# A change to a kernel

A Trainium2 kernel in raw Bass. Each change is traced through the code before it is run; then its result is given, and at the end why.

## The inputs

From the reference program:

~~~python
D_MODEL = 1024
BATCH = 1
SEQ = 256
DEPTH = 1
DA_HEADS = 8
DA_HEAD_DIM = 64
DA_V_DIM = 2 * DA_HEAD_DIM
DA_QK_WIDTH = DA_HEADS * 2 * DA_HEAD_DIM
DA_V_WIDTH = DA_HEADS * DA_V_DIM
DA_Q_BLOCK = 128
SSD_D_INNER = 2 * D_MODEL
SSD_HEAD_DIM = 64
SSD_HEADS = SSD_D_INNER // SSD_HEAD_DIM
SSD_GROUPS = 4
SSD_HEADS_PER_GROUP = SSD_HEADS // SSD_GROUPS
SSD_D_STATE = 128
SSD_BC_WIDTH = SSD_GROUPS * SSD_D_STATE
SSD_XBC_WIDTH = SSD_D_INNER + 2 * SSD_BC_WIDTH
SSD_CONV = 4
SSD_CHUNK = 256
DT_MIN = 0.001
DT_MAX = 0.1
N_BRANCHES = 2
IN_SPLITS = (DA_QK_WIDTH, DA_QK_WIDTH, DA_V_WIDTH, SSD_D_INNER, SSD_XBC_WIDTH, SSD_HEADS, N_BRANCHES * D_MODEL)
IN_WIDTH = sum(IN_SPLITS)
PEER_N_KEYS = 128
PEER_N_EXPERTS = PEER_N_KEYS * PEER_N_KEYS
PEER_HEADS = 8
PEER_TOPK = 16
PEER_QUERY_DIM = 256
PEER_HALF_DIM = PEER_QUERY_DIM // 2
PEER_TOKEN_BLOCK = 512
ALPHA = (2 * DEPTH) ** 0.25
BETA = (8 * DEPTH) ** -0.25
EPS = 1e-5
DEPTH_2 = 2
N_MIXERS = 2
EPS_2 = 1e-6
D_QK = 64
def setup_inputs(seed=0):
    out = dict(first_inputs(seed))
    for name, value in second_inputs(seed + 1).items():
        if name != "x":
            out[name + "_2"] = value
    return out
def setup_inputs(seed=0):
    import zlib
    import numpy as np
    out = dict(_drawn_inputs(seed))
    spreads = {}
    factors = {'b_ada': 3.083,
     'conv_b': 8.0,
     'd_skip': 5.095,
     'ssd_norm_w': 3.871,
     'lambda_q1': 3.062,
     'lambda_k1': 6.973,
     'lambda_q2': 6.687,
     'lambda_k2': 8.0,
     'da_subln_w': 3.752,
     'norm_mix_g_2': 2.744,
     'final_norm_g_2': 2.83,
     'rec_conv_b_2': 3.11,
     'rec_b_a_2': 8.0,
     'rec_b_x_2': 8.0,
     'att_kv_norm_g_2': 8.0}
    for name, (base, spread) in spreads.items():
        noise = np.random.default_rng([zlib.crc32(name.encode()), seed]).standard_normal(out[name].shape)
        drawn = base * np.exp(spread * noise) if base else spread * noise
        out[name] = jnp.asarray(drawn.astype(out[name].dtype))
    for name, factor in factors.items():
        out[name] = (out[name] * factor).astype(out[name].dtype)
    return out
~~~

## The kernel

This version passes the check below. Parts that the changes do not touch are left out, as marked.

~~~python
import math
from contextlib import ExitStack
import concourse.bass as bass
import numpy as np
from concourse import mybir
F32 = mybir.dt.float32
U32 = mybir.dt.uint32
ALU = mybir.AluOpType
ACT = mybir.ActivationFunctionType
AX = mybir.AxisListType
P = 128
TOK = 256
TT = TOK // P
D = 1024
DC = D // P
COLS = 256
SLOTS = 4
TILE = DC * COLS
NEG = -3.0e38
FAR = 1.0e30
HEADS = 8
DA_SCALE = 64 ** -0.5
LAMBDA_INIT = 0.8 - 0.6 * math.exp(0.0)
SSD_HEADS = 32
GROUPS = 4
EPS = 1e-5
EPS_2 = 1e-6
ALPHA = 2.0 ** 0.25
TOPK = 16
EXPERTS = 128 * 128
RG_C = 8.0
H_ATT = 16
H_IDX = 8
ATT_SCALE = 64 ** -0.5
IDX_W_SCALE = (8 ** -0.5) * (64 ** -0.5)
KEEP = 64
BUCKETS = 32
WIDE = P + TOK
STREAM = [("q", 1, 4), ("k", 1, 4), ("v", 1, 4), ("xbc", 1, 12), ("z", 1, 8), ("g", 1, 8),
# ... lines 40 to 43 left out
def _number_tiles():
    tile, colt = 0, 0
    for name, groups, cols in STREAM:
        TILE0[name], COLT0[name] = tile, colt
        tile += groups * cols
        colt += 0 if name == "uk_uv" else cols
    return tile
N_TILES = _number_tiles()
PARAMS = [("b_ada", 48), ("conv_w", 96), ("conv_b", 24), ("ssd_norm_w", 16), ("d_skip", 16), ("subln", 1),
# ... lines 53 to 55 left out
ROWS = [("dt_bias", 32), ("a_log", 32), ("lambda_q1", 64), ("lambda_k1", 64), ("lambda_q2", 64), ("lambda_k2", 64)]
CONSTS = [("ident", P), ("ones", P), ("dist", WIDE), ("triu", TOK), ("iota", TOPK), ("flip", P)]
def offsets(table):
    at, out = 0, {}
    for name, n in table:
        out[name] = (at, at + n)
        at += n
    return out, at
def plan_jobs():
    jobs = ["mod_a"]
    jobs += [("s", 0, 0), ("s", 0, 1)]
    for h in range(HEADS):
        if h == 1:
            jobs.append("dt")
        if h == 4:
            jobs += ["mod_b", "cum0", "cum1"]
        jobs.append(("t", h))
        if h + 1 < HEADS:
            jobs += [("s", h + 1, 0), ("s", h + 1, 1)]
        jobs.append(("o", h))
    jobs += [("yn", h) for h in range(HEADS)]
    jobs += [("xs", i) for i in range(8)] + [("cb", g) for g in range(GROUPS)]
    jobs += [("cr", 0), ("cr", 1)]
    for pair in range(SSD_HEADS // 2):
        if pair + 1 < SSD_HEADS // 2:
            jobs += [("cr", 2 * pair + 2), ("cr", 2 * pair + 3)]
        jobs.append(("y", pair))
    jobs += [("gn", g) for g in range(GROUPS)]
    jobs += ["mean1", "var1"]
    jobs += [("h2", i) for i in range(4)]
    jobs += [("sc", c) for c in range(16)]
    jobs += ["mean2", "var2"]
    jobs += ["rms_mix0"] + [("rg", c) for c in range(8)] + ["rms_mlp0"]
    jobs += ["bv", "rms_mix1", "wi", "rms_c", "ctok"] + [("dot", h) for h in range(H_IDX)]
    jobs += [("ql", h) for h in range(H_ATT)]
    jobs += [("lg", 0), ("lg", 1)]
    for h in range(H_ATT):
        if h + 2 < H_ATT:
            jobs.append(("lg", h + 2))
        jobs += [("pt", h), ("ol", h)]
        if h % 2 == 1:
            jobs.append(("ot", h // 2))
    jobs += ["rms_mlp1", "rms_fin"]
    return {name: n for n, name in enumerate(jobs)}
JOBS = plan_jobs()
def beside_head(h):
    return [("xbc", t) for t in range(3 * h, 3 * h + 3)] if h < 4 else [("z", t) for t in range(2 * h - 8, 2 * h - 6)]
VALUES_BESIDE = [range(0), range(0), range(0), range(0), range(0, 2), range(2, 5), range(5, 8), range(8, 11)]
def program(nc, io):
    PO, NPAR = offsets(PARAMS)
    RO, NROW = offsets(ROWS)
    CO, NCON = offsets(CONSTS)
    ctx = ExitStack()
    with ctx:
        def sb(name, shape, dt=F32):
            return ctx.enter_context(nc.sbuf_tensor(name, shape, dt))
        sems = {}
        def S(name):
            if name not in sems:
                sems[name] = ctx.enter_context(nc.semaphore(name))
            return sems[name]
        ring = sb("ring", [P, SLOTS, TILE])
        X = sb("X", [P, DC, TOK])
        H = sb("H", [P, DC, TOK])
        PROJ = sb("PROJ", [P, 72, TOK])
        V = sb("V", [P, TT, D])
        CONV = sb("CONV", [P, 24, TOK])
        AUX = sb("AUX", [P, 32, TOK])
        SCR = sb("SCR", [P, 3840])
# ... lines 125 to 131 left out
        RS = AUX[:, 31, :]
        PS = ctx.enter_context(nc.psum_tensor("PS", [P, 8, 512], F32))
        def pc(name, i=0, n=1):
            a = PO[name][0] + i
            return par[:, a:a + n]
        def row(name):
            return rows[:, RO[name][0]:RO[name][1]]
        def cst(name, a=0, b=None):
            return con[:, CO[name][0] + a:CO[name][1] if b is None else CO[name][0] + b]
        ident, ones = cst("ident"), cst("ones")
        def flat(ap):
            return ap.rearrange("p a b -> p (a b)")
        def over(ap, n):
            return ap.rearrange("p (o k) -> p o k", o=1).broadcast_to([P, n, ap.shape[1]])
        def each(ap, n):
            return ap.rearrange("p a (b o) -> p a b o", o=1).broadcast_to([P, ap.shape[1], ap.shape[2], n])
        Q, K, Z, XBC, G = (PROJ[:, a:b, :] for a, b in ((0, 8), (8, 16), (16, 32), (32, 56), (56, 72)))
        YA, MIX, YS = PROJ[:, 0:8, :], PROJ[:, 8:16, :], PROJ[:, 32:48, :]
        SC = [[SCR[:, (2 * b + j) * WIDE:(2 * b + j + 1) * WIDE] for j in range(2)] for b in range(2)]
        AM = [SCR[:, (4 + b) * WIDE:(5 + b) * WIDE] for b in range(2)]
        AT = [SCR[:, (6 + b) * WIDE:(7 + b) * WIDE] for b in range(2)]
        AB = [SCR[:, (8 + b) * WIDE:(9 + b) * WIDE] for b in range(2)]
        adaW = AUX[:, :, :].rearrange("p (s k) n -> p s k n", s=SLOTS)
        adaE = PROJ[:, 8:40, :].rearrange("p (s k) n -> p s k n", s=SLOTS)
        def ada_done(i, s):
            return 4 * DC * i + 2 * DC * (s // 2) + 2 * (DC - 1) + s % 2 + 1
        XDT = flat(AUX[:, 0:16, :]).rearrange("p (t n) -> p t n", t=TT)
        CB = flat(AUX[:, 16:22, :]).rearrange("p (g n) -> p g n", g=GROUPS)
        SEG = flat(AUX[:, 22:28, :]).rearrange("p (b n) -> p b n", n=WIDE)
        dt_, dtA, cum, dtx, dty, dtz, arow = (dts[:, i] for i in range(7))
        def bank(job):
            return PS[:, 4 + JOBS[job] % 4, :]
        def wait_made(e, job):
            n = JOBS[job]
            e.wait_ge(S(f"job_made{n % 4}"), n // 4 + 1)
        def made(ins, job):
            ins.then_inc(S(f"job_made{JOBS[job] % 4}"), 1)
        def wait_taken(e, job):
            n = JOBS[job]
            e.wait_ge(S(f"job_taken{n % 4}"), n // 4 + 1)
        def taken(ins, job):
            ins.then_inc(S(f"job_taken{JOBS[job] % 4}"), 1)
        def open_bank(e, job):
            n = JOBS[job]
            if n >= 4:
                e.wait_ge(S(f"job_taken{n % 4}"), n // 4)
            return PS[:, 4 + n % 4, :]
        def colt(name, t):
            return COLT0[name] + t
        def acc(n, c):
            return PS[:, n % 2, c * TOK:(c + 1) * TOK]
        def wait_column(e, name, t, groups=1):
            last = TILE0[name] + t * groups + groups - 1
            e.wait_ge(S(f"tile_used{last % SLOTS}"), last // SLOTS + 1)
        def evacuated(ins, name, t):
            ins.then_inc(S(f"pair_taken{colt(name, t) % 2}"), 1)
        def wait_evacuated(e, name, t):
            n = colt(name, t)
            e.wait_ge(S(f"pair_taken{n % 2}"), 2 * (n // 2 + 1))
# ... lines 191 to 194 left out
            def __init__(self, eng, name):
                self.eng, self.sem, self.n = eng, S(name), 0
            def did(self, ins):
                ins.then_inc(self.sem, 1)
                self.n += 1
            def settle(self):
                self.eng.wait_ge(self.sem, self.n)
        UV = [flat(AUX[:, 8 * i:8 * i + 8, :]) for i in range(4)] + \
             [flat(CONV[:, 8 * i:8 * i + 8, :]) for i in range(3)] + [flat(V[:, :, :])]
        NB = len(UV)
        SPT = HEADS * TOPK
        SLOTS_ALL = TT * SPT
        ND = 4
        H2T = flat(PROJ[:, 0:8, :]).rearrange("p (t n) -> p t n", t=TT)
        QT = PROJ[:, 16:32, :]
        SCO = flat(PROJ[:, 32:48, :]).rearrange("p (t c n) -> p t c n", t=TT, c=16)
        CAND = flat(PROJ[:, 48:64, :]).rearrange("p (t n) -> p t n", t=TT)
        HOT = flat(PROJ[:, 64:66, :]).rearrange("p (j a b) -> p j a b", j=2, a=TOPK)
        TV = SCR[:, 0:512].rearrange("p (t c k) -> p t c k", t=TT, c=16)
        TI = SCR[:, 512:1024].bitcast(U32).rearrange("p (t c k) -> p t c k", t=TT, c=16)
        TIF = SCR[:, 1024:1536].rearrange("p (t c k) -> p t c k", t=TT, c=16)
        TS = SCR[:, 1536:1792].rearrange("p (t h k) -> p t h k", t=TT, h=HEADS)
        TP = SCR[:, 1792:2048].bitcast(U32).rearrange("p (t h k) -> p t h k", t=TT, h=HEADS)
        RANK = SCR[:, 2048:2080].bitcast(U32).rearrange("p (j k) -> p j k", j=2)
        RANKF = SCR[:, 2304:2336].rearrange("p (j k) -> p j k", j=2)
        KEYS = SCR[:, 2816:2848].rearrange("p (j k) -> p j k", j=2)
        EIDX = SCR[:, 3328:3584].bitcast(U32).rearrange("p (t n) -> p t n", t=TT)
        GT = SCR[:, 3584:3840].rearrange("p (t h k) -> p t h k", t=TT, h=HEADS)
        GS_ = small[:, 128:144]
        EPS_COL, EPS2_COL = small[:, 225:226], small[:, 226:227]
        H_GAIN, H_SHIFT, X_GAIN, X_SHIFT = (small[:, a:a + 8] for a in (96, 104, 112, 120))
        DOT = small[:, 176:192]
        GEL = small[:, 192:208]
        W16 = small[:, 208:224]
        PRODS = [flat(PROJ[:, 8 + 4 * i:12 + 4 * i, :]) for i in range(2)]
        DIAG = [PROJ[:, 66 + i // 2, P * (i % 2):P * (i % 2) + P] for i in range(ND)]
        gflat = GT.rearrange("p t h k -> p t (h k)")
        def slot_done(e, n):
            e.wait_ge(S(f"uv_used{n % NB}"), n // NB + 1)
        def y_chunk(t, c):
            return PS[:, (2 if t == 0 else 0) + c // 4, P * (c % 4):P * (c % 4) + P]
        GATE, XR, XCV, RR, II, AA, T1, YR = (PROJ[:, 8 * i:8 * i + 8, :] for i in range(8))
        RGW = flat(CONV[:, 0:16, :]).rearrange("p (g n i m) -> p g n i m", g=2, n=8, i=2)
        HID = PROJ[:, 0:32, :]
        RL = [PROJ[:, 32 + i, :] for i in range(8)]
        SQ2 = PROJ[:, 64:72, :]
        BIAS = flat(CONV[:, :, :]).rearrange("p (h n) -> p h n", h=H_ATT)
        QT2, QI, KI, CR, CN = PROJ[:, 0:8, :], PROJ[:, 8:12, :], PROJ[:, 12, :], PROJ[:, 13, :], PROJ[:, 14, :]
        CTOK = PROJ[:, 15, :].rearrange("p (t c) -> p t c", t=TT)
        QLAT = PROJ[:, 16:32, :]
        w8 = flat(PROJ[:, 32:56, :]).rearrange("p (n k) -> p n k", k=WIDE)
        SCW, TMP, TMP2, MSK = w8[:, 0, :], w8[:, 1, :], w8[:, 2, :], w8[:, 3, :]
        PR = [w8[:, 4 + i, :] for i in range(4)]
        PT = [w8[:, 8 + i, :] for i in range(2)]
        OL = [w8[:, 10 + i, 0:TOK] for i in range(4)]
        OT = PROJ[:, 56:64, :]
        WI = small[:, 0:16].rearrange("p (t h) -> p t h", t=TT)
        BVS = AUX[0:16, 0:2, :].rearrange("p a b -> p (a b)")
        WWI = flat(AUX[:, 2:4, :])[:, 0:64].rearrange("p (k h) -> p k h", k=DC)
        SELH = flat(AUX[:, 4:6, :])[0:BUCKETS, 0:WIDE]
        RELB = flat(AUX[:, 6:8, :])[0:BUCKETS, 0:H_ATT]
        SK = PROJ[:, 70, :].rearrange("p (j k) -> p j k", j=2)
        RGC = small[:, 16:32]
        MX, SM = small[:, 32:64], small[:, 64:96]
        def SQA(h):
            return PROJ[:, 8 + h, :]
        ukuv = ring[:, (TILE0["uk_uv"]) % SLOTS, :]
        UK = ukuv[:, 0:1024].rearrange("p (g c) -> p g c", g=8)
        UVV = ukuv[:, 1024:2048].rearrange("p (h v) -> p h v", h=H_ATT)
# ... lines 264 to 266 left out
            def load(i, s):
                sp.dma_start(ring[:, s, :], io["stream"][SLOTS * i + s]).then_inc(S(f"tile_landed{s}"), 16)
# ... lines 269 to 283 left out
        def _(pe):
            def tile_wait(name, i):
                t = TILE0[name] + i
                pe.wait_ge(S(f"tile_landed{t % SLOTS}"), 16 * (t // SLOTS + 1))
                return ring[:, t % SLOTS, :].rearrange("p (k n) -> p k n", k=DC)
            def tile_done(ins, name, i):
                ins.then_inc(S(f"tile_used{(TILE0[name] + i) % SLOTS}"), 1)
            def project(name, t, src, groups=1, ready=None):
                n = colt(name, t)
                if n >= 2:
                    pe.wait_ge(S(f"pair_taken{n % 2}"), 2 * (n // 2))
                for g in range(groups):
                    w = tile_wait(name, t * groups + g)
                    for c in range(2):
                        for k in range(DC):
                            if ready and c == 0:
                                ready(g * DC + k)
                            mm = pe.matmul(acc(n, c), w[:, k, c * P:(c + 1) * P], src[:, g * DC + k, :],
                                           start=(g == 0 and k == 0 and (c == 0 or groups == 1)),
                                           stop=(g == groups - 1 and k == DC - 1), skip_group_check=groups > 1)
                    tile_done(mm, name, t * groups + g)
            def h_from(i):
                return lambda k: pe.wait_ge(S("h_ready"), i * DC + k + 1)
            def taken_from(name):
                def ready(k):
                    n = colt(name, k // 2)
                    pe.wait_ge(S(f"pair_taken{n % 2}"), 2 * (n // 2) + k % 2 + 1)
                return ready
            def sum_chunks(job, src, n, width=TOK, ready=None):
                o = open_bank(pe, job)
                for k in range(n):
                    if ready:
                        ready(k)
                    mm = pe.matmul(o[:, 0:width], ones, src[:, k, :], start=(k == 0), stop=(k == n - 1))
                made(mm, job)
# ... lines 319 to 338 left out
            def scores(h):
                for j in range(2):
                    o = open_bank(pe, ("s", h, j))
                    q, k = Q[64 * j:64 * j + 64, h, :], K[64 * j:64 * j + 64, h, :]
                    pe.matmul(o[:, 0:P], q[:, 0:P], k[:, 0:P], start=True, stop=True)
                    mm = pe.matmul(o[:, P:WIDE], q[:, P:TOK], k[:, :], start=True, stop=True)
                    made(mm, ("s", h, j))
            def attend_transpose(h):
                o = open_bank(pe, ("t", h))
                pe.wait_ge(S("da_diff"), h + 1)
                a = AM[h % 2]
                pe.transpose(o[:, 0:P], a[:, 0:P], ident)
                pe.transpose(o[:, P:2 * P], a[:, P:2 * P], ident)
                made(pe.transpose(o[:, 2 * P:3 * P], a[:, 2 * P:3 * P], ident), ("t", h))
            def attend(h):
                o = open_bank(pe, ("o", h))
                wait_taken(pe, ("t", h))
                at = AT[h % 2]
                pe.matmul(o[:, 0:TOK], V[:, 0, h * P:(h + 1) * P], at[:, 0:TOK], start=True, stop=False)
                made(pe.matmul(o[:, P:TOK], V[:, 1, h * P:(h + 1) * P], at[:, TOK:WIDE], start=False, stop=True), ("o", h))
# ... lines 359 to 406 left out
            for g in range(GROUPS):
# ... lines 408 to 410 left out
                made(pe.matmul(o[:, TOK:WIDE], b[:, P:TOK], c[:, P:TOK], start=True, stop=True), ("cb", g))
            def cum_row(h):
                o = open_bank(pe, ("cr", h))
                pe.matmul(o[:, 0:TOK], dtA[:, 0, h:h + 1].broadcast_to([P, P]), cst("triu"), start=True, stop=False)
                made(pe.matmul(o[:, P:TOK], dtA[:, 1, h:h + 1].broadcast_to([P, P]), cst("triu", 0, P),
                               start=False, stop=True), ("cr", h))
            cum_row(0)
            cum_row(1)
            project("g", 2, H)
            for pair in range(SSD_HEADS // 2):
                if pair in (2, 4, 6, 8, 10):
                    project("g", 2 + pair // 2, H)
                if pair + 1 < SSD_HEADS // 2:
                    cum_row(2 * pair + 2)
                    cum_row(2 * pair + 3)
                o = open_bank(pe, ("y", pair))
                if pair == 0:
                    for i in (4, 5, 6, 7):
                        wait_taken(pe, ("xs", i))
                for e in range(2):
                    h = 2 * pair + e
                    pe.wait_ge(S("ssd_w"), h + 1)
                    w = SEG[:, h % 4, :]
                    y = o[64 * e:64 * e + 64, :]
                    pe.matmul(y[:, 0:TOK], XDT[:, 0, 64 * h:64 * h + 64], w[:, 0:TOK], start=True, stop=False)
                    mm = pe.matmul(y[:, P:TOK], XDT[:, 1, 64 * h:64 * h + 64], w[:, TOK:WIDE], start=False, stop=True)
                made(mm, ("y", pair))
            pe.wait_ge(S("ya_ready"), 1)
            for t in range(4):
# ... lines 440 to 449 left out
            def key_scores(t):
                if t == 0:
                    pe.wait_ge(S("sk_landed"), 16)
                wait_evacuated(pe, "query", t)
                for c in (2 * t, 2 * t + 1):
                    o = open_bank(pe, ("sc", c))
                    for u in range(TT):
                        mm = pe.matmul(o[:, u * P:(u + 1) * P], QT[:, c, u * P:(u + 1) * P], SK[:, c % 2, :],
                                       start=True, stop=True)
                    made(mm, ("sc", c))
            def weigh_value(n):
                t, k, b = n // SPT, n % SPT, n % NB
                pe.wait_ge(S("diag_ready"), n + 1)
                for c in range(DC):
                    mm = pe.matmul(y_chunk(t, c), UV[b][:, D + c * P:D + (c + 1) * P], DIAG[n % ND],
                                   start=(k == 0 and c % 4 == 0), stop=(k == SPT - 1), skip_group_check=True)
                mm.then_inc(S(f"uv_used{b}"), 1)
            for t in range(8):
# ... lines 468 to 484 left out
            def rms(job, k):
                sum_chunks(job, SQ2, DC, ready=lambda c: pe.wait_ge(S("rms_square"), DC * (k - 1) + c + 1))
            rms("rms_mix0", 1)
            def gate_products(c0):
                pe.wait_ge(S("xcv_sum"), c0 + 4)
                for c in range(c0, c0 + 4):
                    o = open_bank(pe, ("rg", c))
                    n, oc = c // 2, c % 2
                    for g in range(2):
                        for k in range(2):
                            mm = pe.matmul(o[:, g * TOK:(g + 1) * TOK], RGW[:, g, 2 * n + k, oc, :], XCV[:, 2 * n + k, :],
                                           start=(k == 0), stop=(k == 1))
                    made(mm, ("rg", c))
# ... lines 498 to 581 left out
            def logits(h):
                o = open_bank(pe, ("lg", h))
                if h == 0:
                    pe.wait_ge(S("bias_landed"), 32)
                    for i in range(12, 16):
                        wait_taken(pe, ("ql", i))
                pe.matmul(o[:, 0:WIDE], cst("flip"), BIAS[:, h, :], start=True, stop=False)
                pe.matmul(o[:, 0:P], QLAT[:, h, 0:P], CN[:, 0:P], start=False, stop=False)
                made(pe.matmul(o[:, P:WIDE], QLAT[:, h, P:TOK], CN, start=False, stop=True), ("lg", h))
# ... lines 591 to 644 left out
        def _(act):
            st = Steps(act, "act_step")
            def on(*a, **k):
                st.did(act.activation(*a, **k))
            act.dma_start(rows[:, :], io["rows"]).then_inc(S("rows_landed"), 16)
            for s in range(SLOTS):
                act.dma_start(flat(adaW[:, s]), io["ada"][s]).then_inc(S(f"ada_landed{s}"), 16)
            for s in range(SLOTS):
                act.dma_start(flat(adaE[:, s]), io["ada"][SLOTS + s]).then_inc(S(f"ada_early{s}"), 16)
            act.dma_start(wdt[:, :, :], io["wdt"]).then_inc(S("wdt_landed"), 16)
            act.wait_ge(S("params_landed"), 32)
            act.activation(small[:, 240:248], pc("c", 0, 8), ACT.Silu).then_inc(S("c_ready"), 1)
            def ada_load(i):
                for s in range(SLOTS):
                    act.wait_ge(S("ada_tiles"), ada_done(i - 1 if i > 2 else 0, s))
                    act.dma_start(flat(adaW[:, s]), io["ada"][4 * i + s]).then_inc(S(f"ada_landed{s}"), 16)
            ada_load(2)
            act.wait_ge(S("h_ready"), DC)
            act.activation(X[:, :, :], X[:, :, :], ACT.Copy, scale=ALPHA).then_inc(S("x_scaled"), 1)
            act.wait_ge(S("lam_dots"), 2)
            act.activation(small[:, 18:20], small[:, 16:18], ACT.Exp).then_inc(S("lam_exp"), 1)
            def copy_out(name, t, dst):
                n = colt(name, t)
                wait_column(act, name, t)
                for c in range(2):
                    evacuated(act.activation(dst(c), acc(n, c), ACT.Copy), name, t)
# ... lines 671 to 676 left out
            def da_exp(h):
                act.wait_ge(S("da_negmax"), h + 1)
                for j in range(2):
                    for t in range(TT):
                        k = 2 * j + t
                        s = SC[h % 2][j][:, 0:P] if t == 0 else SC[h % 2][j][:, P:WIDE]
                        act.activation(s, s, ACT.Exp, bias=small[:, 8 * (h % 2) + k:8 * (h % 2) + k + 1],
                                       accum_out=small[:, 8 * (h % 2) + 4 + k:8 * (h % 2) + 5 + k]).then_inc(S("da_exp"), 1)
            dest = {"xbc": XBC, "z": Z, "g": G}
            def g_out(t):
                copy_out("g", t, lambda c: G[:, 2 * t + c, :])
            for h in range(HEADS):
# ... lines 689 to 693 left out
                wait_made(act, ("t", h))
                taken(act.activation(AT[h % 2], bank(("t", h))[:, 0:WIDE], ACT.Copy), ("t", h))
                wait_made(act, ("o", h))
                taken(act.activation(YA[:, h, :], bank(("o", h))[:, 0:TOK], ACT.Copy), ("o", h))
                if h == 2:
                    act.wait_ge(S("rows_landed"), 16)
                    on(arow[:, 0, :], row("a_log"), ACT.Exp)
                    act.wait_ge(S("dt_negabs"), 1)
                    on(flat(dty), flat(dtx), ACT.Exp)
                    st.settle()
                    act.activation(flat(dtz), flat(dty), ACT.Ln, bias=1.0).then_inc(S("dt_ln"), 1)
            for h in range(HEADS):
                if h == 0:
                    wait_taken(act, ("o", 7))
                    wait_taken(act, ("o", 6))
                    g_out(0)
                act.activation(SQA(h), YA[:, h, :], ACT.Square).then_inc(S("da_square"), 1)
            for c in range(24):
                act.wait_ge(S("conv_sum"), c + 1)
                act.activation(CONV[:, c, :], CONV[:, c, :], ACT.Silu).then_inc(S("conv_ready"), 1)
            g_out(1)
            act.activation(Z[:, :, :], Z[:, :, :], ACT.Silu).then_inc(S("z_ready"), 1)
            act.wait_ge(S("da_var"), 1)
            act.activation(MIX[:, :, :], MIX[:, :, :], ACT.Sqrt).then_inc(S("da_rstd"), 1)
            g_out(2)
            for h in range(SSD_HEADS):
                if h % 4 == 0 and 4 <= h <= 20:
                    g_out(2 + h // 4)
                wait_taken(act, ("cr", h))
                act.activation(SEG[:, h % 4, :], SEG[:, h % 4, :], ACT.Exp).then_inc(S("decay_ready"), 1)
            for c in range(0, 16, 8):
                act.activation(G[:, c:c + 8, :], G[:, c:c + 8, :], ACT.Sigmoid).then_inc(S("g_ready"), 1)
            for c in range(16):
                act.wait_ge(S("ys_gated"), c + 1)
                act.activation(CONV[:, c, :], YS[:, c, :], ACT.Square).then_inc(S("ys_square"), 1)
            act.wait_ge(S("eps_set"), 1)
            for g in range(GROUPS):
                wait_made(act, ("gn", g))
                taken(act.activation(AUX[:, 28 + g, :], bank(("gn", g))[:, 0:TOK], ACT.Sqrt, scale=1.0 / 512, bias=EPS_COL), ("gn", g))
            def norm_help(k):
                for c in range(DC):
                    if c < DC - 1:
                        act.wait_ge(S("centered"), (DC - 1) * (k - 1) + c + 1)
                    else:
                        wait_taken(act, f"mean{k}")
                    act.activation(PROJ[:, 48 + c, :], H[:, c, :], ACT.Square).then_inc(S("ln_square"), 1)
                wait_made(act, f"var{k}")
                taken(act.activation(RS[:, :], bank(f"var{k}")[:, 0:TOK], ACT.Sqrt, scale=1.0 / D, bias=EPS_COL), f"var{k}")
            norm_help(1)
            act.dma_start(PROJ[:, 70, :], io["sk"]).then_inc(S("sk_landed"), 16)
            for c in range(DC):
                act.wait_ge(S("h_ready"), DC + c + 1)
                act.activation(X[:, c, :], X[:, c, :], ACT.Identity, scale=X_GAIN[:, c:c + 1], bias=X_SHIFT[:, c:c + 1])\
                    .then_inc(S("x_scaled"), 1)
            def score_out(t):
                for c in (2 * t, 2 * t + 1):
                    wait_made(act, ("sc", c))
                    taken(act.activation(SCO[:, :, c, :], bank(("sc", c))[:, 0:TOK].rearrange("p (t n) -> p t n", t=TT),
                                         ACT.Copy), ("sc", c))
            def gate_exp(j):
                t, h = j // HEADS, j % HEADS
                act.wait_ge(S("top_shifted"), j + 1)
                act.activation(GT[:, t, h, :], GT[:, t, h, :], ACT.Exp, accum_out=GS_[:, j:j + 1]).then_inc(S("top_exp"), 1)
            def gelu(n):
                act.wait_ge(S("dot_ready"), n + 1)
                act.activation(GEL[:, n % 16:n % 16 + 1], DOT[:, n % 16:n % 16 + 1], ACT.Gelu).then_inc(S("gelu_ready"), 1)
            def weight(n):
                t, k, col = n // SPT, n % SPT, n % 16
                act.wait_ge(S("gates_ready"), n // TOPK + 1)
                act.wait_ge(S("gelu_ready"), n + 1)
                act.activation(W16[:, col:col + 1], GEL[:, col:col + 1], ACT.Copy, scale=gflat[:, t, k:k + 1])\
                    .then_inc(S("weight_ready"), 1)
                if n >= ND:
                    slot_done(act, n - ND)
                act.wait_ge(S("weight_ready"), n + 1)
                act.activation(DIAG[n % ND], ident, ACT.Copy, scale=W16[:, col:col + 1]).then_inc(S("diag_ready"), 1)
            for t in range(8):
                copy_out("query", t, lambda c: QT[:, 2 * t + c, :])
# ... lines 772 to 790 left out
            for b in range(NB):
                act.wait_ge(S(f"uv_used{b}"), SLOTS_ALL // NB)
            act.dma_start(flat(CONV[:, 0:16, :]), io["rgw"]).then_inc(S("rgw_landed"), 16)
            act.dma_start(WWI[:, :, :], io["wwi"]).then_inc(S("bias_consts_landed"), 16)
            act.dma_start(SELH, io["selh"]).then_inc(S("bias_consts_landed"), 16)
            act.dma_start(RELB, io["relb"]).then_inc(S("bias_consts_landed"), 16)
            norm_help(2)
            def rms_help(job, last=None):
                for c in range(DC):
                    if last:
                        n = colt(last, c // 2)
                        act.wait_ge(S(f"pair_taken{n % 2}"), 2 * (n // 2) + c % 2 + 1)
                    else:
                        act.wait_ge(S("x_ready"), c + 1)
                    act.activation(SQ2[:, c, :], X[:, c, :], ACT.Square).then_inc(S("rms_square"), 1)
                wait_made(act, job)
                taken(act.activation(RS[:, :], bank(job)[:, 0:TOK], ACT.Sqrt, scale=1.0 / D, bias=EPS2_COL), job)
            act.wait_ge(S("lam_negabs"), 1)
            on(RGC[:, 8:16], RGC[:, 0:8], ACT.Exp)
            st.settle()
            act.activation(RGC[:, 0:8], RGC[:, 8:16], ACT.Ln, bias=1.0).then_inc(S("lam_ln"), 1)
            rms_help("rms_mix0")
            def rec_gate_out(t):
                n = colt("rec_in", t)
                wait_column(act, "rec_in", t)
                for c in range(2):
                    evacuated(act.activation(GATE[:, 2 * (t - 4) + c, :], acc(n, c), ACT.Gelu_apprx_tanh), "rec_in", t)
            def sigmoids(c0):
                for c in range(c0, c0 + 4):
                    wait_made(act, ("rg", c))
                    b = bank(("rg", c))
                    on(RR[:, c, :], b[:, 0:TOK], ACT.Sigmoid, bias=pc("rec_b_a", c))
                    taken(act.activation(II[:, c, :], b[:, TOK:2 * TOK], ACT.Sigmoid, bias=pc("rec_b_x", c)), ("rg", c))
# ... lines 824 to 834 left out
            for c in (0, 4):
                act.wait_ge(S("u_square"), c // 4 + 1)
                act.activation(T1[:, c:c + 4, :], T1[:, c:c + 4, :], ACT.Sqrt, scale=-1.0).then_inc(S("u_root"), 1)
            rec_gate_out(7)
            rms_help("rms_mlp0", "rec_out")
            def mlp(layer):
                up = f"up{layer}"
                n0, t0 = COLT0[up], TILE0[up]
                with act.Fori(0, 4) as i:
                    for s in range(4):
                        act.wait_ge(S(f"tile_used{(t0 + s) % SLOTS}"), (t0 + s) // SLOTS + 1 + i)
                        for c in range(2):
                            act.wait_ge(S("hidden"), 32 * layer + 1 + i * 8)
                            act.activation(RL[2 * s + c], acc(n0 + s, c), ACT.Relu)\
                                .then_inc(S(f"pair_taken{(n0 + s) % 2}"), 1)
# ... lines 850 to 860 left out
            def att_q_out(t):
                copy_out("att_in", t, lambda c: QT2[:, 2 * (t - 3) + c, :])
# ... lines 863 to 877 left out
            def att_exp(h):
                act.wait_ge(S("lg_negmax"), h + 1)
                for t in range(TT):
                    p = PR[h % 4][:, 0:P] if t == 0 else PR[h % 4][:, P:WIDE]
                    k = 2 * (h % 4) + t
                    act.activation(p, p, ACT.Exp, bias=MX[:, k:k + 1], accum_out=SM[:, k:k + 1]).then_inc(S("lg_exp"), 1)
            att_exp(0)
            for h in range(H_ATT):
# ... lines 886 to 898 left out
        def _(dve):
# ... lines 900 to 990 left out
            for h in range(HEADS):
                da_scores(h)
                if h == 0:
                    dve.wait_ge(S("lam_exp"), 1)
                    did(dve.scalar_tensor_tensor(small[:, 20:21], small[:, 19:20], -LAMBDA_INIT, small[:, 18:19],
                                                 ALU.add, ALU.subtract))
                    settle()
                if h == 1:
                    dve.wait_ge(S("rows_landed"), 16)
                    wait_made(dve, "dt")
                    taken(dve.tensor_tensor(dt_[:, :, :], bank("dt")[:, 0:64].rearrange("p (t n) -> p t n", t=TT),
                                            over(row("dt_bias"), TT), ALU.add), "dt")
                    wait_taken(dve, "dt")
                    dve.scalar_tensor_tensor(flat(dtx), flat(dt_), -1.0, flat(dt_), ALU.mult, ALU.min).then_inc(S("dt_negabs"), 1)
                if h < 4:
                    ada(2 + h, 4 * h)
                da_combine(h)
                if h == 3:
                    dve.wait_ge(S("dt_ln"), 1)
                    did(dve.scalar_tensor_tensor(flat(dt_), flat(dt_), 0.0, flat(dtz), ALU.max, ALU.add))
                    settle()
                    dve.scalar_tensor_tensor(dtA[:, :, :], dt_[:, :, :], -1.0, over(arow[:, 0, :], TT), ALU.mult, ALU.mult)\
                        .then_inc(S("dta_ready"), 1)
                if h == 4:
                    wait_made(dve, "mod_b")
                    taken(dve.tensor_tensor(mod[:, 16:48], bank("mod_b")[:, 0:32], pc("b_ada", 16, 32), ALU.add), "mod_b")
                    wait_taken(dve, "mod_b")
                    did(dve.tensor_scalar(mod[:, 32:40], mod[:, 32:40], 1.0, None, ALU.add))
# ... lines 1019 to 1022 left out
                    did(dve.tensor_scalar(X_GAIN, g, ALPHA, None, ALU.mult))
                    did(dve.tensor_scalar(X_SHIFT, b, ALPHA, None, ALU.mult))
                    settle()
                    did(dve.tensor_tensor(H_SHIFT, H_SHIFT, mod[:, 24:32], ALU.add))
                    for t in range(TT):
                        wait_made(dve, f"cum{t}")
                        taken(dve.tensor_copy(cum[:, t, :], bank(f"cum{t}")[:, 0:32]), f"cum{t}")
                        wait_taken(dve, f"cum{t}")
                if 4 <= h < 7:
                    for t in range(4 * (h - 4), 4 * (h - 4) + 4):
                        wait_evacuated(dve, "xbc", t)
                    conv(8 * (h - 4), 8, XBC, "conv_w", "conv_b", 24, CONV, "conv_sum")
            for h in range(HEADS):
                wait_made(dve, ("yn", h))
                taken(dve.tensor_scalar(MIX[:, h, :], bank(("yn", h))[:, 0:TOK], 1.0 / P, EPS, ALU.mult, ALU.add), ("yn", h))
            for h in range(4, 8):
                wait_taken(dve, ("yn", h))
            dve.reciprocal(MIX[:, :, :], MIX[:, :, :]).then_inc(S("da_var"), 1)
            did(dve.tensor_scalar(small[:, 21:22], pc("subln"), 1.0 - LAMBDA_INIT, None, ALU.mult))
            for i in range(8):
                wait_made(dve, ("xs", i))
                t, q = i % 2, i // 2
                taken(dve.tensor_tensor(XDT[:, t, 512 * q:512 * q + 512].rearrange("p (h n) -> p h n", n=64),
                                        bank(("xs", i)).rearrange("p (h n) -> p h n", n=64),
                                        dt_[:, t, 8 * q:8 * q + 8].rearrange("p (h o) -> p h o", o=1).broadcast_to([P, 8, 64]),
                                        ALU.mult), ("xs", i))
            for g in range(GROUPS):
                wait_made(dve, ("cb", g))
                b = bank(("cb", g))
                did(dve.tensor_tensor(CB[:, g, 0:TOK], b[:, 0:TOK], cst("triu"), ALU.mult))
                taken(dve.tensor_tensor(CB[:, g, TOK:WIDE], b[:, TOK:WIDE], cst("triu", 0, P), ALU.mult), ("cb", g))
            settle()
            for g in range(GROUPS):
                wait_taken(dve, ("cb", g))
            dve.wait_ge(S("da_rstd"), 1)
            dve.scalar_tensor_tensor(YA[:, :, :], YA[:, :, :], small[:, 21:22], MIX[:, :, :], ALU.mult, ALU.mult)\
                .then_inc(S("ya_ready"), 1)
            def segment(h):
                wait_made(dve, ("cr", h))
                b = bank(("cr", h))
                if h >= 4:
                    wait_made(dve, ("y", (h - 4) // 2))
                did(dve.tensor_scalar(SEG[:, h % 4, 0:TOK], b[:, 0:TOK], cum[:, 0, h:h + 1], 0.0, ALU.subtract, ALU.min))
                taken(dve.tensor_scalar(SEG[:, h % 4, TOK:WIDE], b[:, P:TOK], cum[:, 1, h:h + 1], 0.0,
                                        ALU.subtract, ALU.min), ("cr", h))
            def weigh(h):
                dve.wait_ge(S("decay_ready"), h + 1)
                dve.tensor_tensor(SEG[:, h % 4, :], SEG[:, h % 4, :], CB[:, h // 8, :], ALU.mult).then_inc(S("ssd_w"), 1)
            def gate_out(pair):
                wait_made(dve, ("y", pair))
                taken(dve.scalar_tensor_tensor(YS[:, pair, :], CONV[:, pair, :], pc("d_skip", pair), bank(("y", pair))[:, 0:TOK],
                                               ALU.mult, ALU.add), ("y", pair))
                wait_taken(dve, ("y", pair))
                if pair == 0:
                    dve.wait_ge(S("z_ready"), 1)
                dve.tensor_tensor(YS[:, pair, :], YS[:, pair, :], Z[:, pair, :], ALU.mult).then_inc(S("ys_gated"), 1)
            segment(0)
            segment(1)
            for pair in range(SSD_HEADS // 2):
                if pair >= 1:
                    gate_out(pair - 1)
                if pair + 1 < SSD_HEADS // 2:
                    segment(2 * pair + 2)
                weigh(2 * pair)
                if pair + 1 < SSD_HEADS // 2:
                    segment(2 * pair + 3)
                weigh(2 * pair + 1)
            gate_out(SSD_HEADS // 2 - 1)
            dve.wait_ge(S("g_ready"), 2)
            for t in range(4):
                n = colt("attn", t)
                wait_column(dve, "attn", t)
                for c in range(2):
                    k = 2 * t + c
                    evacuated(dve.tensor_tensor(MIX[:, k, :], acc(n, c), G[:, k, :], ALU.mult), "attn", t)
            for g in range(GROUPS):
                wait_taken(dve, ("gn", g))
                did(dve.reciprocal(AUX[:, 28 + g, :], AUX[:, 28 + g, :]))
                settle()
                for k in range(4 * g, 4 * g + 4):
                    dve.scalar_tensor_tensor(YS[:, k, :], YS[:, k, :], pc("ssd_norm_w", k), AUX[:, 28 + g, :], ALU.mult, ALU.mult)\
                        .then_inc(S("ys_ready"), 1)
                dve.wait_ge(S("ys_ready"), 4 * (g + 1))
# ... lines 1106 to 1123 left out
            def center(i):
                wait_made(dve, f"mean{i}")
                for c in range(DC):
                    ins = dve.scalar_tensor_tensor(H[:, c, :], bank(f"mean{i}")[:, 0:TOK], -1.0 / D, X[:, c, :], ALU.mult, ALU.add)
                    if c < DC - 1:
                        ins.then_inc(S("centered"), 1)
                    else:
                        taken(ins, f"mean{i}")
                wait_taken(dve, f"mean{i}")
                wait_taken(dve, f"var{i}")
                did(dve.reciprocal(RS[:, :], RS[:, :]))
                settle()
# ... lines 1136 to 1145 left out
            def top16(rows_, vals, idx):
                for half in (0, 8):
                    for r, v in zip(rows_, vals):
                        did(dve.max(v[:, half:half + 8], r))
                    settle()
                    for r, v, x in zip(rows_, vals, idx):
                        did(dve.max_index(x[:, half:half + 8], v[:, half:half + 8], r))
                    settle()
                    if half == 0:
                        for r, v in zip(rows_, vals):
                            did(dve.match_replace(r, v[:, 0:8], r, NEG))
                        settle()
            def pick_keys(j):
                t, h = j // HEADS, j % HEADS
                cs = (2 * h, 2 * h + 1)
                for c in cs:
                    wait_taken(dve, ("sc", c))
                top16([SCO[:, t, c, :] for c in cs], [TV[:, t, c, :] for c in cs], [TI[:, t, c, :] for c in cs])
                did(dve.tensor_copy(TIF[:, t, 2 * h:2 * h + 2, :], TI[:, t, 2 * h:2 * h + 2, :]))
            def pick_pairs(j):
                t, h = j // HEADS, j % HEADS
                cand = CAND[:, t, 256 * h:256 * h + 256]
                did(dve.tensor_tensor(cand.rearrange("p (a b) -> p a b", a=TOPK),
                                      TV[:, t, 2 * h, :].rearrange("p (k o) -> p k o", o=1).broadcast_to([P, TOPK, TOPK]),
                                      over(TV[:, t, 2 * h + 1, :], TOPK), ALU.add))
                settle()
                top16([cand], [TS[:, t, h, :]], [TP[:, t, h, :]])
                dve.tensor_scalar(GT[:, t, h, :], TS[:, t, h, :], TS[:, t, h, 0:1], None, ALU.subtract)\
                    .then_inc(S("top_shifted"), 1)
# ... lines 1175 to 1193 left out
            def gates(j):
                t, h = j // HEADS, j % HEADS
                dve.wait_ge(S("top_exp"), j + 1)
                did(dve.reciprocal(GS_[:, j:j + 1], GS_[:, j:j + 1]))
                settle()
                dve.tensor_scalar(GT[:, t, h, :], GT[:, t, h, :], GS_[:, j:j + 1], None, ALU.mult).then_inc(S("gates_ready"), 1)
            def dot(n):
                b = n % NB
                dve.wait_ge(S(f"uv_landed{b}"), 16 * (n // NB + 1))
                if n >= 2:
                    dve.wait_ge(S("dot_ready"), n - 1)
                dve.tensor_tensor_reduce(PRODS[n % 2], UV[b][:, 0:D], H2T[:, n // SPT, :], 1.0, 0.0, ALU.mult, ALU.add,
                                         DOT[:, n % 16:n % 16 + 1]).then_inc(S("dot_ready"), 1)
            def add_ffn(t):
                slot_done(dve, (t + 1) * SPT - 1)
                for c in range(DC):
                    x = X[:, c, t * P:(t + 1) * P]
                    dve.scalar_tensor_tensor(x, y_chunk(t, c), mod[:, 40 + c:41 + c], x, ALU.mult, ALU.add)\
                        .then_inc(S("y_added"), 1)
# ... lines 1213 to 1247 left out
            def rms_norm(job, g, g0, out_sem="h_ready"):
                wait_taken(dve, job)
                did(dve.reciprocal(RS[:, :], RS[:, :]))
                settle()
                for c in range(DC):
                    dve.scalar_tensor_tensor(H[:, c, :], X[:, c, :], pc(g, g0 + c), RS[:, :], ALU.mult, ALU.mult)\
                        .then_inc(S(out_sem), 1)
            dve.scalar_tensor_tensor(RGC[:, 0:8], pc("rec_lambda", 0, 8), -1.0, pc("rec_lambda", 0, 8), ALU.mult, ALU.min).then_inc(S("lam_negabs"), 1)
            did(dve.tensor_scalar(small[:, 232:240], pc("rec_lambda", 0, 8), 0.0, None, ALU.min))
            dve.wait_ge(S("lam_ln"), 1)
# ... lines 1258 to 1288 left out
            def residual(name):
                for t in range(4):
                    n = colt(name, t)
                    wait_column(dve, name, t)
                    for c in range(2):
                        k = 2 * t + c
                        evacuated(dve.tensor_tensor(X[:, k, :], acc(n, c), X[:, k, :], ALU.add), name, t)
                wait_evacuated(dve, name, 2)
                wait_evacuated(dve, name, 3)
# ... lines 1298 to 1363 left out
            def logit(h):
                wait_made(dve, ("lg", h))
                p = PR[h % 4]
                if h >= 4:
                    wait_made(dve, ("pt", h - 4))
                b = bank(("lg", h))
                m = MX[:, 2 * (h % 4):2 * (h % 4) + 2]
                did(dve.tensor_tensor_reduce(p[:, 0:P], b[:, 0:P], MSK[:, 0:P], 1.0, NEG, ALU.add, ALU.max, m[:, 0:1]))
                taken(dve.tensor_tensor_reduce(p[:, P:WIDE], b[:, P:WIDE], MSK[:, P:WIDE], 1.0, NEG, ALU.add, ALU.max,
                                               m[:, 1:2]), ("lg", h))
                wait_taken(dve, ("lg", h))
                dve.tensor_scalar(m, m, -1.0, None, ALU.mult).then_inc(S("lg_negmax"), 1)
# ... lines 1376 to 1391 left out
def lay_out(np_, inputs):
    a = {k: np_.asarray(v) for k, v in inputs.items()}
    def tiles(w):
        i, o = w.shape
        return w.reshape(i // D, DC, P, o // COLS, COLS).transpose(3, 0, 2, 1, 4).reshape(-1, P, TILE)
    def cols(v):
        return v.reshape(-1, P).T
# ... lines 1399 to 1412 left out
    def dist(q0, n):
        d = (q0 + p_[:, None] - np_.arange(n)[None, :]).astype(f)
        return np_.where(d >= 0, d, f(FAR)).astype(f)
    con = np_.concatenate([np_.eye(P, dtype=f), np_.ones((P, P), f), dist(0, P), dist(P, TOK),
                           (p_[:, None] <= m_[None, :]).astype(f), np_.tile(np_.arange(TOPK, dtype=f), (P, 1)),
# ... lines 1418 to 1427 left out
    return {
# ... lines 1429 to 1431 left out
        "rows": np_.tile(rows, (P, 1)),
# ... lines 1433 to 1442 left out
def kernel(**inputs):
# ... lines 1444 to 1449 left out
    for name, a in lay_out(_np, inputs).items():
        a = _np.ascontiguousarray(a)
        arrays[f"in_{name}_dram"] = a
        io[name] = nc.dram_tensor(f"in_{name}_dram", a.shape, _mybir.dt.from_np(a.dtype), kind="ExternalInput").ap()
    io["bv"] = nc.dram_tensor("bias_by_distance", (H_ATT, WIDE), F32, kind="Internal").ap()
    io["outT"] = nc.dram_tensor("out_0_dram", (P, DC, TOK), F32, kind="ExternalOutput").ap()
# ... lines 1456 to 1460 left out
~~~

## The check

Each version is built for the chip and then run in the instruction-level simulator with its race detector on. The run must end, and the outputs must be finite and agree with the reference within bounds. A version can fail by a data race, a semaphore race, a deadlock, NaN or inf, wrong values, a read of memory that it has not written, or a refusal by the build. The simulator fills memory that was never written with NaN and refuses most reads of bytes that still belong to an earlier tile.

## Change 1, to the kernel above

~~~diff
--- before.py
+++ after.py
@@ -75,10 +75,10 @@
         jobs.append(("o", h))
     jobs += [("yn", h) for h in range(HEADS)]
     jobs += [("xs", i) for i in range(8)] + [("cb", g) for g in range(GROUPS)]
-    jobs += [("cr", 0), ("cr", 1)]
+    jobs += [("cr", h) for h in range(4)]
     for pair in range(SSD_HEADS // 2):
-        if pair + 1 < SSD_HEADS // 2:
-            jobs += [("cr", 2 * pair + 2), ("cr", 2 * pair + 3)]
+        if pair + 2 < SSD_HEADS // 2:
+            jobs += [("cr", 2 * pair + 4), ("cr", 2 * pair + 5)]
         jobs.append(("y", pair))
     jobs += [("gn", g) for g in range(GROUPS)]
     jobs += ["mean1", "var1"]
@@ -153,11 +153,12 @@
         AB = [SCR[:, (8 + b) * WIDE:(9 + b) * WIDE] for b in range(2)]
         adaW = AUX[:, :, :].rearrange("p (s k) n -> p s k n", s=SLOTS)
         adaE = PROJ[:, 8:40, :].rearrange("p (s k) n -> p s k n", s=SLOTS)
+        NSEG = 6
         def ada_done(i, s):
             return 4 * DC * i + 2 * DC * (s // 2) + 2 * (DC - 1) + s % 2 + 1
         XDT = flat(AUX[:, 0:16, :]).rearrange("p (t n) -> p t n", t=TT)
         CB = flat(AUX[:, 16:22, :]).rearrange("p (g n) -> p g n", g=GROUPS)
-        SEG = flat(AUX[:, 22:28, :]).rearrange("p (b n) -> p b n", n=WIDE)
+        SEG = flat(AUX[:, 22:31, :]).rearrange("p (b n) -> p b n", n=WIDE)
         dt_, dtA, cum, dtx, dty, dtz, arow = (dts[:, i] for i in range(7))
         def bank(job):
             return PS[:, 4 + JOBS[job] % 4, :]
@@ -414,15 +415,15 @@
                 pe.matmul(o[:, 0:TOK], dtA[:, 0, h:h + 1].broadcast_to([P, P]), cst("triu"), start=True, stop=False)
                 made(pe.matmul(o[:, P:TOK], dtA[:, 1, h:h + 1].broadcast_to([P, P]), cst("triu", 0, P),
                                start=False, stop=True), ("cr", h))
-            cum_row(0)
-            cum_row(1)
+            for h in range(4):
+                cum_row(h)
             project("g", 2, H)
             for pair in range(SSD_HEADS // 2):
+                if pair + 2 < SSD_HEADS // 2:
+                    cum_row(2 * pair + 4)
+                    cum_row(2 * pair + 5)
                 if pair in (2, 4, 6, 8, 10):
                     project("g", 2 + pair // 2, H)
-                if pair + 1 < SSD_HEADS // 2:
-                    cum_row(2 * pair + 2)
-                    cum_row(2 * pair + 3)
                 o = open_bank(pe, ("y", pair))
                 if pair == 0:
                     for i in (4, 5, 6, 7):
@@ -430,7 +431,7 @@
                 for e in range(2):
                     h = 2 * pair + e
                     pe.wait_ge(S("ssd_w"), h + 1)
-                    w = SEG[:, h % 4, :]
+                    w = SEG[:, h % NSEG, :]
                     y = o[64 * e:64 * e + 64, :]
                     pe.matmul(y[:, 0:TOK], XDT[:, 0, 64 * h:64 * h + 64], w[:, 0:TOK], start=True, stop=False)
                     mm = pe.matmul(y[:, P:TOK], XDT[:, 1, 64 * h:64 * h + 64], w[:, TOK:WIDE], start=False, stop=True)
@@ -716,11 +717,17 @@
             act.wait_ge(S("da_var"), 1)
             act.activation(MIX[:, :, :], MIX[:, :, :], ACT.Sqrt).then_inc(S("da_rstd"), 1)
             g_out(2)
+            for t in range(TT):
+                wait_taken(act, f"cum{t}")
             for h in range(SSD_HEADS):
-                if h % 4 == 0 and 4 <= h <= 20:
-                    g_out(2 + h // 4)
-                wait_taken(act, ("cr", h))
-                act.activation(SEG[:, h % 4, :], SEG[:, h % 4, :], ACT.Exp).then_inc(S("decay_ready"), 1)
+                if h % 4 == 0 and 8 <= h <= 24:
+                    g_out(1 + h // 4)
+                wait_made(act, ("cr", h))
+                if h >= NSEG:
+                    wait_made(act, ("y", (h - NSEG) // 2))
+                b = bank(("cr", h))
+                on(SEG[:, h % NSEG, 0:TOK], b[:, 0:TOK], ACT.Exp, bias=cum[:, 0, h:h + 1])
+                taken(act.activation(SEG[:, h % NSEG, TOK:WIDE], b[:, P:TOK], ACT.Exp, bias=cum[:, 1, h:h + 1]), ("cr", h))
             for c in range(0, 16, 8):
                 act.activation(G[:, c:c + 8, :], G[:, c:c + 8, :], ACT.Sigmoid).then_inc(S("g_ready"), 1)
             for c in range(16):
@@ -1026,8 +1033,7 @@
                     did(dve.tensor_tensor(H_SHIFT, H_SHIFT, mod[:, 24:32], ALU.add))
                     for t in range(TT):
                         wait_made(dve, f"cum{t}")
-                        taken(dve.tensor_copy(cum[:, t, :], bank(f"cum{t}")[:, 0:32]), f"cum{t}")
-                        wait_taken(dve, f"cum{t}")
+                        taken(dve.tensor_scalar(cum[:, t, :], bank(f"cum{t}")[:, 0:32], -1.0, None, ALU.mult), f"cum{t}")
                 if 4 <= h < 7:
                     for t in range(4 * (h - 4), 4 * (h - 4) + 4):
                         wait_evacuated(dve, "xbc", t)
@@ -1057,17 +1063,10 @@
             dve.wait_ge(S("da_rstd"), 1)
             dve.scalar_tensor_tensor(YA[:, :, :], YA[:, :, :], small[:, 21:22], MIX[:, :, :], ALU.mult, ALU.mult)\
                 .then_inc(S("ya_ready"), 1)
-            def segment(h):
-                wait_made(dve, ("cr", h))
-                b = bank(("cr", h))
-                if h >= 4:
-                    wait_made(dve, ("y", (h - 4) // 2))
-                did(dve.tensor_scalar(SEG[:, h % 4, 0:TOK], b[:, 0:TOK], cum[:, 0, h:h + 1], 0.0, ALU.subtract, ALU.min))
-                taken(dve.tensor_scalar(SEG[:, h % 4, TOK:WIDE], b[:, P:TOK], cum[:, 1, h:h + 1], 0.0,
-                                        ALU.subtract, ALU.min), ("cr", h))
             def weigh(h):
-                dve.wait_ge(S("decay_ready"), h + 1)
-                dve.tensor_tensor(SEG[:, h % 4, :], SEG[:, h % 4, :], CB[:, h // 8, :], ALU.mult).then_inc(S("ssd_w"), 1)
+                wait_taken(dve, ("cr", h))
+                dve.scalar_tensor_tensor(SEG[:, h % NSEG, :], SEG[:, h % NSEG, :], 1.0, CB[:, h // 8, :], ALU.min, ALU.mult)\
+                    .then_inc(S("ssd_w"), 1)
             def gate_out(pair):
                 wait_made(dve, ("y", pair))
                 taken(dve.scalar_tensor_tensor(YS[:, pair, :], CONV[:, pair, :], pc("d_skip", pair), bank(("y", pair))[:, 0:TOK],
@@ -1076,17 +1075,12 @@
                 if pair == 0:
                     dve.wait_ge(S("z_ready"), 1)
                 dve.tensor_tensor(YS[:, pair, :], YS[:, pair, :], Z[:, pair, :], ALU.mult).then_inc(S("ys_gated"), 1)
-            segment(0)
-            segment(1)
             for pair in range(SSD_HEADS // 2):
-                if pair >= 1:
-                    gate_out(pair - 1)
-                if pair + 1 < SSD_HEADS // 2:
-                    segment(2 * pair + 2)
                 weigh(2 * pair)
-                if pair + 1 < SSD_HEADS // 2:
-                    segment(2 * pair + 3)
                 weigh(2 * pair + 1)
+                if pair >= 2:
+                    gate_out(pair - 2)
+            gate_out(SSD_HEADS // 2 - 2)
             gate_out(SSD_HEADS // 2 - 1)
             dve.wait_ge(S("g_ready"), 2)
             for t in range(4):
~~~

### Trace

1. The hunks, in order.
 - `plan_jobs`: cr0 to cr3 come first, then each pair places cr(2p+4), cr(2p+5) before y(p). Touches banks 4 to 7 and their `job_made`/`job_taken` counts.
 - `NSEG = 6`; `SEG` grows from AUX 22:28 to AUX 22:31.
 - PE: four `cum_row` calls up front, then two ahead of `project("g", ...)`; `w` is taken at `h % NSEG`.
 - ACT: waits for cum0 and cum1, then two Exp per head straight from PSUM with bias `cum`; `g_out` moves by one group; `decay_ready` goes.
 - DVE: `cum` is stored negated and its waits go; `segment` goes; `weigh` becomes min with 1 then multiply; `gate_out` trails by two pairs.

2. Job numbers. mod_a is 0 and s(0,0), s(0,1) are 1 and 2. The heads give 7*4+2 = 30 jobs, plus dt, mod_b, cum0, cum1, which makes 37. yn reaches 44, xs 52, cb 56. So cr0..cr3 = 57..60, and for p up to 13, cr(2p+4) = 61+3p, cr(2p+5) = 62+3p, y(p) = 63+3p. y13 = 102, y14 = 103, y15 = 104, gn0 = 105. The total stays 48, so later numbers do not move. PE issues cr0..3, then cr4, cr5, y0, the same order as the list.

3. Size and owners of `SEG`. AUX 22:31 is 9*256 = 2304 floats, and 2304/384 = 6 slots, a whole number. `RS` at AUX 31 is outside. Slots 4 and 5 lie in AUX 28 to 30. Earlier, `adaW` for s = 3 covers AUX 24:32. The last printed `ada(2 + h, 4 * h)` call is at h = 3 on DVE, and ACT has since waited for `da_var`, which DVE signals after all heads. The body of `ada` is left out, as is that of `conv`. Later, `AUX[:, 28 + g, :]` is written by ACT after `wait_made(act, ("gn", g))`. ACT itself squares only after `ys_gated` reaches 16, which needs y15, so all PE reads of SEG have ended by then.

4. Can the PE bank order deadlock with ACT and DVE? `open_bank` asks for job n-4.
 - cr4 (61) needs cr0 taken; cr5 (62) needs cr1; y0 (63) needs cr2; cr6 (64) needs cr3. ACT takes heads 0 to 5 with no y wait, so these advance.
 - cr8 (67) needs y0 (63) taken, that is `gate_out(0)`. DVE reaches it after weigh 0 to 5, needing only cr0 to cr5 taken, and y0 is already made.
 - Middle, p = 6: cr16 (79) needs job 75 = y4, by `gate_out(4)`, which follows weigh 12, 13. ACT at head 12 needs y3 made and g_out(4), projected at pair 4. cr17 (80) needs cr14 (76); y6 (81) needs cr15 (77), whose ACT step needs y((15-6)//2) = y4. All are earlier on PE.
 - Last: y14 (103) needs 99 = y12, by `gate_out(12)` at DVE pair 14 after weigh 28, 29; y15 needs cr30 (100). gn0 needs cr31 (101). No cycle.

5. Does `g_out` meet its projection? At p = 2, PE makes cr8 and cr9, then `project("g", 3)`, then y2. ACT at h = 8 calls `g_out(3)` before taking cr8. cr9 (68) needs cr6 taken and y2 (69) needs cr7 taken, both ACT steps before h = 8. The last is p = 10, g7, against h = 24, g_out(7). The groups 3 to 7 match one for one, and each project's previous column with the same parity was evacuated earlier by ACT.

6. SEG reuse. ACT at h = 6 writes slot 0 after `wait_made(act, ("y", (h - NSEG) // 2))`, y0, whose PE reads of heads 0 and 1 are done. y0 also waited `ssd_w` 1 and 2, so DVE's in-place write is done. At h = 31, slot 1, the wait is y12, covering head 25, the slot's previous holder. No gap.

7. Does `weigh` see both Exp halves? It waits only on `taken`, attached to the second activation; the first increments `act_step`. The Trainium skill's PSUM page calls the ScalarE and VectorE queues strict FIFO, and the halves are disjoint. The increment sits on the later engine instruction. The extra 32 `act_step` counts are tracked by `self.n`, so a later `settle` still names a right total. PSUM release is also on that second read, after the first read has been issued ahead of it on the FIFO queue.

8. `cum`. DVE writes it with `taken` attached; ACT waits `wait_taken(act, f"cum{t}")` for both t before the first bias read. The removed DVE waits served the DVE reads in `segment`, which is also removed. No printed reader wants the old sign. The bias is then exp(cr - cum), the same difference as before. `cum[:, 0, h:h + 1]` is a [P, 1] F32 operand, which ScalarE takes as bias. Waits are all at-least waits on counts that each bank raises in job order, so no wait can be met by a different job's increment.

9. Legality of `scalar_tensor_tensor(SEG, 1.0, CB, min, mult)`: both tensors are in SBUF, start at partition 0, 384 columns each. Neighbours on DVE are `gate_out`, which has its own waits. CB was settled before.

10. Value range. The old code clamped the exponent to at most 0 before Exp; the new one clamps after. For sources at or before the target the factor is at most 1 up to rounding on the diagonal. For targets before the source, the difference is positive: up to 127 steps of dt*exp(a_log). Exp in fp32 exceeds range near 88.7, an average step of 0.7. DT_MAX is 0.1, so a head with exp(a_log) above about 7 at that dt gets there. The draw of `a_log` is not printed. If it overflows, SEG holds +inf for a while.

11. Does that inf reach a result? min(inf, 1) = 1, and CB there is 0 by `cst("triu")`, so the product is 0; the inf is never multiplied by 0. PE reads only the weighed slot. NaN does not arise. The stated check speaks of finite outputs; whether the simulator also stops at an inf inside SBUF is not printed, and neither is the `a_log` draw, so a fault there is possible and not shown.

12. Weighing. The riskiest new access is ACT's rewrite of a SEG slot, closed by `wait_made(act, ("y", (h - NSEG) // 2))`; bank order and `g_out` close by the numbers. The one open risk is the unclamped Exp, absorbed by `ALU.min` with 1.0 before the masked product. The forecast is a pass, with an intermediate inf as the main alternative.

Verdict before the run: it passes the check (chance of passing: 64 in 100).

### Result

The version produced NaN or inf.

~~~text
NonfiniteError: dt.float32@PS_set+3584:[[4096, 128], [1, 256]]_acted has 57 nonfinite elements, 0.1739501953125%
~~~

## Trying a fix

Step 10 found it: the unclamped Exp overflows. Offset 3584 is 7*512, bank 7, read over 256 columns as in the first-half Exp; 57 of 32768 results are nonfinite. Step 11's later min cannot help, since the activation result itself is refused.

~~~diff
--- before.py
+++ after.py
@@ -727,6 +727,9 @@
                     wait_made(act, ("y", (h - NSEG) // 2))
                 b = bank(("cr", h))
-                on(SEG[:, h % NSEG, 0:TOK], b[:, 0:TOK], ACT.Exp, bias=cum[:, 0, h:h + 1])
-                taken(act.activation(SEG[:, h % NSEG, TOK:WIDE], b[:, P:TOK], ACT.Exp, bias=cum[:, 1, h:h + 1]), ("cr", h))
+                on(SEG[:, h % NSEG, 0:TOK], b[:, 0:TOK], ACT.Relu, scale=-1.0, bias=cum[:, 0, h:h + 1])
+                taken(act.activation(SEG[:, h % NSEG, TOK:WIDE], b[:, P:TOK], ACT.Relu, scale=-1.0, bias=cum[:, 1, h:h + 1]), ("cr", h))
+                st.settle()
+                wait_taken(act, ("cr", h))
+                act.activation(SEG[:, h % NSEG, :], SEG[:, h % NSEG, :], ACT.Exp, scale=-1.0).then_inc(S("decay_ready"), 1)
             for c in range(0, 16, 8):
                 act.activation(G[:, c:c + 8, :], G[:, c:c + 8, :], ACT.Sigmoid).then_inc(S("g_ready"), 1)
@@ -1034,5 +1037,5 @@
                     for t in range(TT):
                         wait_made(dve, f"cum{t}")
-                        taken(dve.tensor_scalar(cum[:, t, :], bank(f"cum{t}")[:, 0:32], -1.0, None, ALU.mult), f"cum{t}")
+                        taken(dve.tensor_copy(cum[:, t, :], bank(f"cum{t}")[:, 0:32]), f"cum{t}")
                 if 4 <= h < 7:
                     for t in range(4 * (h - 4), 4 * (h - 4) + 4):
@@ -1065,5 +1068,5 @@
                 .then_inc(S("ya_ready"), 1)
             def weigh(h):
-                wait_taken(dve, ("cr", h))
+                dve.wait_ge(S("decay_ready"), h + 1)
                 dve.scalar_tensor_tensor(SEG[:, h % NSEG, :], SEG[:, h % NSEG, :], 1.0, CB[:, h // 8, :], ALU.min, ALU.mult)\
                     .then_inc(S("ssd_w"), 1)
~~~

Relu of cum - cr is never negative, so Exp with scale -1.0 stays at or below 1 up to rounding. Both Relu halves are waited for before Exp, and weigh now waits for decay_ready. Bank order and the six slots stay as changed. The remaining risk is an ordering fault elsewhere in the change that the nonfinite stop hid, such as a left-out reader of cum or AUX 28 to 30; a pass is likely. Chance of passing: 85 in 100.

The patched version passed the check.

The run confirms that bounding the exponent before `ACT.Exp` removes the nonfinite value, and the check finds no other fault in the patched version, which was not run on a chip. It does not show that the stop hid no ordering fault: the patch also replaced the wait in `weigh`, so the wait on `taken` alone was not tested to the end. The patch cures the fault. It gives up the negated `cum` and the two-step form on ACT: each head's Exp now waits for both its Relu halves. The `ALU.min` with 1.0 in `weigh` stays, now almost idle.

## Why change 1 failed

The deciding rule is the check's: it lists "NaN or inf" apart from the finite outputs, and the run stopped at the value where it arose. Before the change, `0.0, ALU.subtract, ALU.min` in `segment` bounded the exponent ahead of the Exp, masked elements included.

On a chip, by the code, min(inf, 1) = 1 meets a zero of `CB`, so likely only the checker objects; not run.

The trace in hindsight. Steps 10 and 11 reached the place and let it go. Step 11 wrote that whether the simulator stops at an inf inside SBUF is "not printed". The check does not limit "NaN or inf" to outputs, which made the stop the likelier reading.

Step 10 also used `DT_MAX` as the size of dt. The printed code caps nothing: `dt_` is max(x, 0) plus `ACT.Ln` of 1 + exp(-|x|). The draw of `a_log` is indeed unprinted, so the overflow was possible rather than certain, but the removed clamp was visible.

Step 7 leaned on the FIFO queue and on the increment of the later engine instruction for the completion of the first half, and the two together show it. The kernel before the change leaned on the same order between the two halves in `segment` and passed the check. In the patched version `st.settle()` waits for the first half before the Exp, and `weigh` waits for `decay_ready`. The bank's release still hangs on the second half's `taken` alone, and the pass settles nothing about that on a chip.

Step 3 says that ACT "squares only after `ys_gated` reaches 16". The code waits for `c + 1` before each square; it is the write to `AUX[:, 28 + g, :]`, after that loop, that stands behind 16, so the step's conclusion holds.

The recounted job numbers of steps 2, 4 and 5 hold.

To carry over. When a change moves a clamp from before an exponential to after it, and the exponent can pass the range of fp32, bound it over the masked elements too. Under a check that rejects inf on the way, a later min and a zero mask do not help.
